# Rescheduling of the background modulation jobs for the next layer within the second FFN product

A Trainium2 kernel in Tile, reviewed for correctness before it was run.

## The reference

~~~python
import math
import jax
import jax.numpy as jnp
from jax import lax
import numpy as np
D_MODEL = 1024
BATCH = 1
SEQ = 1024
DEPTH = 2
GRID_W = 64
CTX_LEN = 256
EPS = 1e-6
N_MOD = 6
MLA_HEADS = 4
Q_LORA = 256
KV_LORA = 128
QK_NOPE = 64
QK_ROPE = 32
V_HEAD = 64
MLA_WIDTH = MLA_HEADS * V_HEAD
MLA_SCALE = (QK_NOPE + QK_ROPE) ** -0.5
ROPE_THETA = 10000.0
Q_BLOCK = 128
SC_WIDTH = 256
SC_KERNEL = 3
SSD_HEADS = 8
SSD_HEAD_DIM = 64
SSD_WIDTH = SSD_HEADS * SSD_HEAD_DIM
SSD_GROUPS = 2
SSD_STATE = 64
SSD_CONV = 3
SSD_CHUNK = 128
SSD_GN = SSD_GROUPS * SSD_STATE
SSD_XBC = SSD_WIDTH + 2 * SSD_GN
D_MIX = MLA_WIDTH + SC_WIDTH + SSD_WIDTH
IN_MLA = Q_LORA + KV_LORA + QK_ROPE
IN_SC = 3 * SC_WIDTH
IN_SSD = SSD_WIDTH + SSD_XBC + 2 * SSD_HEADS
D_IN = IN_MLA + IN_SC + IN_SSD
D_FF = 4 * D_MODEL
kernel_name = 'hybrid_mla_shortconv_ssd_dit_block'
def _rms_norm(x, g):
    xf = x.astype(jnp.float32)
    y = xf * lax.rsqrt(jnp.mean(xf * xf, axis=-1, keepdims=True) + EPS)
    return (y * g.astype(jnp.float32)).astype(x.dtype)
def _modulate(h, shift, scale):
    return h * (1 + scale) + shift
def _dwconv(x, w):
    k = w.shape[0]
    return lax.conv_general_dilated(
        x, w[:, None, :].astype(x.dtype), window_strides=(1,),
        padding=[(k // 2, k // 2)], dimension_numbers=('NWC', 'WIO', 'NWC'),
        feature_group_count=x.shape[-1])
def _axial_rope_tables(rows):
    half = QK_ROPE // 2
    inv_freq = ROPE_THETA ** (-jnp.arange(0, half, 2, dtype=jnp.float32) / half)
    row = jnp.repeat(jnp.arange(rows, dtype=jnp.float32), GRID_W)
    col = jnp.tile(jnp.arange(GRID_W, dtype=jnp.float32), rows)
    ang_r = row[:, None] * inv_freq
    ang_c = col[:, None] * inv_freq
    ang = jnp.concatenate([ang_r, ang_r, ang_c, ang_c], axis=-1)
    return jnp.cos(ang), jnp.sin(ang)
def _apply_rope(x, cos, sin):
    xf = x.astype(jnp.float32)
    a, b, c, d = jnp.split(xf, 4, axis=-1)
    rot = jnp.concatenate([-b, a, -d, c], axis=-1)
    return (xf * cos + rot * sin).astype(x.dtype)
def _split_in(u):
    return u[..., :IN_MLA], u[..., IN_MLA:IN_MLA + IN_SC], u[..., IN_MLA + IN_SC:]
def _mla_kv(u, kv_g, w_ukv, rope):
    b, l, _ = u.shape
    ckv = _rms_norm(u[..., Q_LORA:Q_LORA + KV_LORA], kv_g)
    kv = (ckv @ w_ukv).reshape(b, l, MLA_HEADS, QK_NOPE + V_HEAD)
    k_nope, v = kv[..., :QK_NOPE], kv[..., QK_NOPE:]
    k_rope = u[..., Q_LORA + KV_LORA:]
    if rope is not None:
        k_rope = _apply_rope(k_rope, rope[0], rope[1])
    k_rope = jnp.broadcast_to(k_rope[:, :, None, :], (b, l, MLA_HEADS, QK_ROPE))
    return jnp.concatenate([k_nope, k_rope], axis=-1), v
def _mla_q(u, q_g, w_uq, rope):
    b, l, _ = u.shape
    cq = _rms_norm(u[..., :Q_LORA], q_g)
    q = (cq @ w_uq).reshape(b, l, MLA_HEADS, QK_NOPE + QK_ROPE)
    if rope is not None:
        q_rope = _apply_rope(q[..., QK_NOPE:], rope[0][:, None, :], rope[1][:, None, :])
        q = jnp.concatenate([q[..., :QK_NOPE], q_rope], axis=-1)
    return q
def _softmax_attend(q, k, v):
    s = jnp.einsum('bqhd,bkhd->bhqk', q, k).astype(jnp.float32) * MLA_SCALE
    p = jax.nn.softmax(s, axis=-1).astype(v.dtype)
    return jnp.einsum('bhqk,bkhd->bqhd', p, v)
def _blocked_attention(q, k, v):
    b, l, h, d = q.shape
    nb = l // Q_BLOCK
    qb = q.reshape(b, nb, Q_BLOCK, h, d).transpose(1, 0, 2, 3, 4)
    o = lax.map(lambda qi: _softmax_attend(qi, k, v), qb)
    return o.transpose(1, 0, 2, 3, 4).reshape(b, l, h * V_HEAD)
def _short_conv(u, w):
    gate_b, gate_c, val = jnp.split(u, 3, axis=-1)
    return gate_b * _dwconv(gate_c * val, w)
def _segsum_exp(cs):
    t = cs.shape[-1]
    diff = cs[..., :, None] - cs[..., None, :]
    mask = jnp.tril(jnp.ones((t, t), dtype=bool))
    return jnp.exp(jnp.where(mask, diff, -jnp.inf))
def _ssd_chunked(xs, dt, a, bm, cm, h0):
    b, l, h, p = xs.shape
    nc = l // SSD_CHUNK
    rep = h // SSD_GROUPS
    f32 = jnp.float32
    xdt = (xs.astype(f32) * dt[..., None]).reshape(b, nc, SSD_CHUNK, h, p)
    bc = jnp.repeat(bm.astype(f32), rep, axis=2).reshape(b, nc, SSD_CHUNK, h, SSD_STATE)
    cc = jnp.repeat(cm.astype(f32), rep, axis=2).reshape(b, nc, SSD_CHUNK, h, SSD_STATE)
    la = (dt * a).reshape(b, nc, SSD_CHUNK, h).transpose(0, 3, 1, 2)
    cs = jnp.cumsum(la, axis=-1)
    scores = jnp.einsum('bclhn,bcshn->bhcls', cc, bc) * _segsum_exp(cs)
    y_diag = jnp.einsum('bhcls,bcshp->bclhp', scores, xdt)
    decay_states = jnp.exp(cs[..., -1:] - cs).transpose(0, 2, 3, 1)
    states = jnp.einsum('bclhn,bclhp->bchpn', bc, xdt * decay_states[..., None])
    states = jnp.concatenate([h0[:, None], states], axis=1)
    chunk_tot = jnp.pad(cs[..., -1], ((0, 0), (0, 0), (1, 0)))
    decay_chunk = _segsum_exp(jnp.cumsum(chunk_tot, axis=-1))
    new_states = jnp.einsum('bhzc,bchpn->bzhpn', decay_chunk, states)
    state_decay = jnp.exp(cs).transpose(0, 2, 3, 1)[..., None]
    y_off = jnp.einsum('bclhn,bchpn->bclhp', cc, new_states[:, :-1]) * state_decay
    y = (y_diag + y_off).reshape(b, l, h, p)
    return y, new_states[:, -1]
def _ssd_prepare(u, conv_w, conv_b, dt_bias):
    b, l, _ = u.shape
    z = u[..., :SSD_WIDTH]
    xbc = jax.nn.silu(_dwconv(u[..., SSD_WIDTH:SSD_WIDTH + SSD_XBC], conv_w) + conv_b)
    xs = xbc[..., :SSD_WIDTH].reshape(b, l, SSD_HEADS, SSD_HEAD_DIM)
    bm = xbc[..., SSD_WIDTH:SSD_WIDTH + SSD_GN].reshape(b, l, SSD_GROUPS, SSD_STATE)
    cm = xbc[..., SSD_WIDTH + SSD_GN:].reshape(b, l, SSD_GROUPS, SSD_STATE)
    dt_raw = u[..., SSD_WIDTH + SSD_XBC:].reshape(b, l, 2, SSD_HEADS).astype(jnp.float32)
    dt = jax.nn.softplus(dt_raw + dt_bias.astype(jnp.float32))
    return z, xs, bm, cm, dt
def _bidir_ssd(xs, bm, cm, dt, a, h0):
    flip = lambda t: jnp.flip(t, axis=1)
    xs2 = jnp.stack([xs, flip(xs)])
    bm2 = jnp.stack([bm, flip(bm)])
    cm2 = jnp.stack([cm, flip(cm)])
    dt2 = jnp.stack([dt[:, :, 0], flip(dt[:, :, 1])])
    y2, h_final = jax.vmap(_ssd_chunked)(xs2, dt2, a, bm2, cm2, h0)
    return y2[0] + flip(y2[1]), h_final
def _ssd_output(y, xs, z, d_skip, norm_g):
    b, l = z.shape[0], z.shape[1]
    y = (y + d_skip.astype(jnp.float32)[:, None] * xs.astype(jnp.float32)).reshape(b, l, SSD_WIDTH)
    g = (y * jax.nn.silu(z.astype(jnp.float32))).reshape(b, l, SSD_GROUPS, SSD_WIDTH // SSD_GROUPS)
    g = g * lax.rsqrt(jnp.mean(g * g, axis=-1, keepdims=True) + EPS)
    return (g.reshape(b, l, SSD_WIDTH) * norm_g.astype(jnp.float32)).astype(z.dtype)
def _ffn_sublayer(x, shift, scale, gate, p):
    h = _modulate(_rms_norm(x, p['g_pre_ffn']), shift, scale)
    f = jnp.square(jax.nn.relu(h @ p['w_ff1'])) @ p['w_ff2']
    return x + gate * _rms_norm(f, p['g_post_ffn'])
def _layer(x, xc, mod, mod_c, rope, need_ctx, p):
    sh1, sc1, g1, sh2, sc2, g2 = jnp.split(mod[:, None, :], N_MOD, axis=-1)
    csh1, csc1, cg1, csh2, csc2, cg2 = jnp.split(mod_c, N_MOD, axis=-1)
    bsz, lc = xc.shape[0], xc.shape[1]
    h = _modulate(_rms_norm(x, p['g_pre_mix']), sh1, sc1)
    hc = _modulate(_rms_norm(xc, p['g_pre_mix']), csh1, csc1)
    ua, us, um = _split_in(h @ p['w_in'])
    uca, ucs, ucm = _split_in(hc @ p['w_in'])
    k, v = _mla_kv(ua, p['mla_kv_norm'], p['w_ukv'], rope)
    kc, vc = _mla_kv(uca, p['mla_kv_norm'], p['w_ukv'], None)
    q = _mla_q(ua, p['mla_q_norm'], p['w_uq'], rope)
    y_att = _blocked_attention(q, jnp.concatenate([kc, k], axis=1), jnp.concatenate([vc, v], axis=1))
    y_sc = _short_conv(us, p['sc_conv_w'])
    a = -jnp.exp(p['ssd_a_log'].astype(jnp.float32))
    zc, xsc, bmc, cmc, dtc = _ssd_prepare(ucm, p['ssd_conv_w'], p['ssd_conv_b'], p['ssd_dt_bias'])
    z, xs, bm, cm, dt = _ssd_prepare(um, p['ssd_conv_w'], p['ssd_conv_b'], p['ssd_dt_bias'])
    h0 = jnp.zeros((2, bsz, SSD_HEADS, SSD_HEAD_DIM, SSD_STATE), jnp.float32)
    yc_scan, h_ctx = _bidir_ssd(xsc, bmc, cmc, dtc, a, h0)
    y_scan, _ = _bidir_ssd(xs, bm, cm, dt, a, h_ctx)
    y_ssd = _ssd_output(y_scan, xs, z, p['ssd_d'], p['ssd_norm'])
    y = jnp.concatenate([y_att, y_sc, y_ssd], axis=-1) @ p['w_out']
    x = x + g1 * _rms_norm(y, p['g_post_mix'])
    x = _ffn_sublayer(x, sh2, sc2, g2, p)
    if need_ctx:
        qc = _mla_q(uca, p['mla_q_norm'], p['w_uq'], None)
        yc_att = _softmax_attend(qc, kc, vc).reshape(bsz, lc, MLA_WIDTH)
        yc_sc = _short_conv(ucs, p['sc_conv_w'])
        yc_ssd = _ssd_output(yc_scan, xsc, zc, p['ssd_d'], p['ssd_norm'])
        yc = jnp.concatenate([yc_att, yc_sc, yc_ssd], axis=-1) @ p['w_out']
        xc = xc + cg1 * _rms_norm(yc, p['g_post_mix'])
        xc = _ffn_sublayer(xc, csh2, csc2, cg2, p)
    return x, xc
def setup_inputs(seed: int = 0) -> dict:
    key = jax.random.key(seed)
    k = jax.random.split(key, 25)
    f32 = jnp.float32
    L = DEPTH
    def nrm(i, shape, scale):
        return jax.random.normal(k[i], shape, f32) * scale
    def gain(i, shape):
        return 1.0 + 0.1 * jax.random.normal(k[i], shape, f32)
    dt0 = jnp.exp(jax.random.uniform(k[16], (L, 2, SSD_HEADS), f32, math.log(1e-3), math.log(1e-1)))
    return {
        'x': nrm(0, (BATCH, SEQ, D_MODEL), 1.0),
        'c': nrm(1, (BATCH, D_MODEL), 1.0),
        'ctx': nrm(2, (BATCH, CTX_LEN, D_MODEL), 1.0),
        'c_ctx': nrm(3, (D_MODEL,), 1.0),
        'w_mod': nrm(4, (L, D_MODEL, N_MOD * D_MODEL), 0.5 * D_MODEL ** -0.5),
        'b_mod': nrm(5, (L, N_MOD * D_MODEL), 0.02),
        'g_pre_mix': gain(6, (L, D_MODEL)),
        'w_in': nrm(7, (L, D_MODEL, D_IN), D_MODEL ** -0.5),
        'mla_q_norm': gain(8, (L, Q_LORA)),
        'w_uq': nrm(9, (L, Q_LORA, MLA_HEADS * (QK_NOPE + QK_ROPE)), Q_LORA ** -0.5),
        'mla_kv_norm': gain(10, (L, KV_LORA)),
        'w_ukv': nrm(11, (L, KV_LORA, MLA_HEADS * (QK_NOPE + V_HEAD)), KV_LORA ** -0.5),
        'sc_conv_w': nrm(12, (L, SC_KERNEL, SC_WIDTH), SC_KERNEL ** -0.5),
        'ssd_conv_w': nrm(13, (L, SSD_CONV, SSD_XBC), SSD_CONV ** -0.5),
        'ssd_conv_b': nrm(14, (L, SSD_XBC), 0.02),
        'ssd_a_log': jnp.log(jax.random.uniform(k[15], (L, 2, SSD_HEADS), f32, 1.0, 16.0)),
        'ssd_dt_bias': dt0 + jnp.log(-jnp.expm1(-dt0)),
        'ssd_d': gain(17, (L, SSD_HEADS)),
        'ssd_norm': gain(18, (L, SSD_WIDTH)),
        'w_out': nrm(19, (L, D_MIX, D_MODEL), D_MIX ** -0.5),
        'g_post_mix': gain(20, (L, D_MODEL)),
        'g_pre_ffn': gain(21, (L, D_MODEL)),
        'w_ff1': nrm(22, (L, D_MODEL, D_FF), D_MODEL ** -0.5),
        'w_ff2': nrm(23, (L, D_FF, D_MODEL), D_FF ** -0.5),
        'g_post_ffn': gain(24, (L, D_MODEL)),
    }
def reference(x, c, ctx, c_ctx, w_mod, b_mod, g_pre_mix, w_in, mla_q_norm, w_uq, mla_kv_norm, w_ukv,
              sc_conv_w, ssd_conv_w, ssd_conv_b, ssd_a_log, ssd_dt_bias, ssd_d, ssd_norm, w_out,
              g_post_mix, g_pre_ffn, w_ff1, w_ff2, g_post_ffn):
    rows = x.shape[1] // GRID_W
    rope = _axial_rope_tables(rows)
    xc = ctx
    s_lat = jax.nn.silu(c)
    s_ctx = jax.nn.silu(c_ctx)
    for i in range(DEPTH):
        p = {
            'g_pre_mix': g_pre_mix[i], 'w_in': w_in[i],
            'mla_q_norm': mla_q_norm[i], 'w_uq': w_uq[i],
            'mla_kv_norm': mla_kv_norm[i], 'w_ukv': w_ukv[i],
            'sc_conv_w': sc_conv_w[i],
            'ssd_conv_w': ssd_conv_w[i], 'ssd_conv_b': ssd_conv_b[i],
            'ssd_a_log': ssd_a_log[i], 'ssd_dt_bias': ssd_dt_bias[i],
            'ssd_d': ssd_d[i], 'ssd_norm': ssd_norm[i],
            'w_out': w_out[i], 'g_post_mix': g_post_mix[i],
            'g_pre_ffn': g_pre_ffn[i], 'w_ff1': w_ff1[i], 'w_ff2': w_ff2[i],
            'g_post_ffn': g_post_ffn[i],
        }
        mod = s_lat @ w_mod[i] + b_mod[i]
        mod_c = s_ctx @ w_mod[i] + b_mod[i]
        x, xc = _layer(x, xc, mod, mod_c, rope, i < DEPTH - 1, p)
    return x
_drawn_inputs = setup_inputs
def setup_inputs(seed=0):
    import zlib
    import numpy as np
    out = dict(_drawn_inputs(seed))
    spreads = {}
    factors = {'ctx': 7.738,
     'c_ctx': 3.72,
     'mla_q_norm': 8.0,
     'w_uq': 2.956,
     'mla_kv_norm': 8.0,
     'ssd_conv_b': 7.041,
     'ssd_d': 3.321}
    for name, (base, spread) in spreads.items():
        noise = np.random.default_rng([zlib.crc32(name.encode()), seed]).standard_normal(out[name].shape)
        drawn = base * np.exp(spread * noise) if base else spread * noise
        out[name] = jnp.asarray(drawn.astype(out[name].dtype))
    for name, factor in factors.items():
        out[name] = (out[name] * factor).astype(out[name].dtype)
    return out
~~~

## The kernel before

This version passed the check below.

Parts that the change does not touch are left out, as marked.

~~~python
from contextlib import ExitStack
import concourse.bass as bass
import concourse.tile as tile
from concourse import mybir
F32 = mybir.dt.float32
F32R = mybir.dt.float32r
AF = mybir.ActivationFunctionType
ALU = mybir.AluOpType
AX = mybir.AxisListType
BF16 = mybir.dt.bfloat16
PSUM = bass.MemoryType.PSUM
DRAM = bass.MemoryType.DRAM
P = 128
DEPTH = 2
D = 1024
NCTX = 256
NLAT = 1024
T = NCTX + NLAT
NT = T // P
NC_T = NCTX // P
KT = D // P
HEADS = 4
DFF = 4 * D
EPS = 1e-6
SCALE = 96 ** -0.5
WU = 2048
U_XBC, U_SC, U_Z, U_WA, U_OUT, U_FF1, U_FF2, U_END = 0, 3, 6, 8, 10, 14, 30, 46
K_GPM, K_GPF, K_BMOD, K_GQ, K_GKV, K_SCW, K_CW, K_CB, K_NG, K_END = 0, 8, 16, 64, 66, 68, 74, 92, 98, 102
R_GPOST, R_GPOSTF, R_BG1, R_BG2, R_ALOG, R_DTB, R_D, R_END = 0, 1024, 2048, 3072, 4096, 4112, 4128, 4640
C_ID, C_TF, C_TB, C_SGT, C_SLT, C_ONE, C_DEL, C_M, C_SEL, C_MSK, C_END = 0, 128, 256, 384, 512, 640, 768, 772, 776, 1288, 1544
BIG = float(2.0 ** 100)
ATT_ORDER = """Q:0 H4:3 A2:3 S11:1 A3:3 E02:1 L4:3 M:0 E00:1 S10:1 T0:2 E01:1 R11:1 R10:1 G:0 H0:2 S12:1 R12:1 A4:3 T1:2 L0:2
q:0 S00:0 X:3 H1:2 C1:1 Y:3 T2:2 H2:2 Z:3 E11:1 L1:2 A0:2 S01:0 T3:2 R00:0 L2:2 R01:0 A1:2 E10:1 E12:1 N0:1 S02:0 R02:0 C0:0
H3:2 L3:2 T4:2 N1:1"""
def emit(tc, A, depth=DEPTH):
    nc = tc.nc
    es = ExitStack()
    def pool(name, side="left", space=None):
        kw = {} if space is None else {"space": space}
        return tc.tile_pool(name=name, bufs=1, side=side, reuse_waits="tile", **kw)
    cp = es.enter_context(pool("cp"))
    wr = es.enter_context(pool("wr"))
    dp = es.enter_context(tc.tile_pool(name="dp", bufs=1, space=DRAM))
    PS = {}
# ... lines 45 to 50 left out
    def psum(kind):
        return PS["p"].tile([P, 512], F32, tag=kind, name="ps_" + kind, bufs=PS["b"][kind])
# ... lines 53 to 89 left out
    svec = cp.tile([P, KT, 2], F32, name="svec")
    dma(svec, A["cc"])
    cst = cp.tile([P, C_SEL], F32, name="cst")
# ... lines 93 to 95 left out
    expn = cp.tile([P, 4], F32, name="expn")
    nc.vector.memset(expn, -0.5)
    expm = cp.tile([P, 1], F32, name="expm")
    nc.vector.memset(expm, -1.0)
    stmp = cp.tile([P, KT, 2], F32, name="stmp")
# ... lines 101 to 109 left out
    dt = cp.tile([P, NT, 16], F32, name="dt")
    for L in range(depth):
        t_ = cp.tile([P, K_END], F32, name=f"pk{L}")
        dma(t_, A["pk"][L])
        pk.append(t_)
        modc.append([[cp.tile([P, 2, KT], F32, name=f"mod{L}_{s}_{w}") for w in range(2)]
                     for s in range(2)])
        grow.append([[dp.tile([1, D], F32, name=f"g{L}_{s}_{w}") for w in range(2)] for s in range(2)])
    MB = 512
    NB = MB // P
# ... lines 120 to 138 left out
    def mod_half(mp, L, v, half, streams, mb, nk, nb, off=False, pre=False, ab=6):
        h0 = half * mb
        raws = []
        def fetch(k0):
            raws.append(mp.tile([P, nk, mb], F32, tag="raw", name="mraw", bufs=nb))
            tc.keep_in_program_order(nc.sync.dma_start(
                out=raws[-1], in_=A["w_mod"][L, k0 * P:(k0 + nk) * P, v * D + h0:v * D + h0 + mb].rearrange("(k p) c -> p k c", p=P)))
        if pre:
            for i in range(nb):
                fetch(i * nk)
            yield
        accs = {s: mp.tile([P, mb], F32, tag="acc", name="acc", bufs=ab if mb < 512 else 2) for s in streams}
        for k0 in range(0, KT, nk):
# ... lines 152 to 154 left out
            for k in range(nk):
                for s in streams:
                    if s and off:
                        pr = mp.tile([P, mb], F32, tag="pr", name="pr", bufs=2) if k0 + k else accs[s]
# ... lines 159 to 165 left out
        for s in streams:
# ... lines 167 to 171 left out
            rows, rowb = (mp.tile([P, mb], F32, tag="row", name=n_, bufs=2) if mb < 512 else
                          mp.tile([P, nk, mb], F32, tag="raw", name=n_, bufs=nb)[:, 0, :] for n_ in ("mrow", "mrowb"))
# ... lines 174 to 179 left out
    def mod_start(sp_):
        svx = sp_.tile([P, KT, 32], F32, name="svx")
        nc.vector.memset(svx, 0.0)
        copy("v", svx[:, :, 0:2], svec)
        for half in range(2):
            h0 = half * MB
            accs = [sp_.tile([P, MB], F32, tag="acc", name="sacc", bufs=4) for s in range(2)]
            ps = psum("s")
            for q in range(4):
                for v in (1, 0):
                    raw = sp_.tile([P, 2, MB], F32, tag="raw", name="sraw", bufs=8)
# ... lines 191 to 202 left out
            row = sp_.tile([P, MB], F32, tag="acc", name="srow", bufs=4)[0:32]
# ... lines 204 to 210 left out
    bg, late = [], []
    def tick(n=1, defer=False, pre=False):
        for _ in range(n):
            while len(late) > int(defer) - 1 and late:
                next(late.pop(0), None)
            if pre and late:
                next(late[-1], None)
            if bg:
                it = bg.pop(0)()
                next(it)
                late.append(it)
                if not defer:
                    next(late.pop(0), None)
    class WPool:
# ... lines 225 to 228 left out
        def load(self, L, u, eh="a", el="vp", n=WU, raws=None):
            p_, b = self.slots[self.n % len(self.slots)]
            self.n += 1
            hi, lo = (p_.tile([P, WU], F32R, tag="w", name="w" + x_, bufs=b) for x_ in "hl")
# ... lines 233 to 235 left out
        def fetch(L, u, n=WU):
            h = n // 2
            for q in range(2):
                raw = wr.tile([P, WU // 2], F32, tag="raw", name="wraw", bufs=2)
# ... lines 240 to 254 left out
    def norm_tile(p_, xt):
        ss = p_.tile([P, 2], F32, tag="ss", name="ss", bufs=4)
        junk = p_.tile([P, D], BF16, tag="junk", name="junk", bufs=1)
# ... lines 258 to 262 left out
    def prep_k(p_, xns, mc, hi, lo, kinds="t", eng="vp"):
        n = len(xns) * P
        for k in range(KT):
# ... lines 266 to 268 left out
            h32 = p_.tile([P, n], F32, tag="h32", name="h32", bufs=2)
# ... lines 270 to 283 left out
    def h_alloc(h, g, gs):
        i = gs.index(g)
        h[g[0]] = tuple(hps[0 if g in gs[:len(gs) // 2] else 1].tile([P, KT, (g[1] - g[0]) * P], F32R, tag=f"h{i}{x_}", name=f"h{i}{x_}", bufs=1) for x_ in "hl")
    class Strassen:
        ALONE = 7
        def __init__(self, L, pairs, ctx=None):
# ... lines 290 to 294 left out
            self.a7 = [[dp.tile([2, P, self.n2], F32, name=f"a7_{L}_{i}_{g}") for g in range(8)] for i in range(8)]
        def load(self, p_, t, nb, act=False):
            xt = self.x[t] = p_.tile([P, D], F32, tag="x", name="x", bufs=nb)
# ... lines 298 to 302 left out
        def halves(self, pool_, vs):
            for i in vs:
                self.h7[i] = [pool_.tile([P, 4, self.n], F32R, name=f"s{i}{x_}") for x_ in "hl"]
        def slots(self, pool_, k):
            self.ws += [(pool_, f"w7_{len(self.ws) + i}") for i in range(k)]
        def slot(self):
            p_, tag = self.ws[self.wn % len(self.ws)]
            self.wn += 1
            return [p_.tile([P, 512], F32R, tag=tag + x_, name="w" + x_, bufs=1) for x_ in "hl"]
        wn = 0
        def part1(self, p, kinds="tg", act=2):
            L = self.L
            xns = [self.x.pop(t) for t in self.pairs[p]]
            h = self.h32[p] = self.xq.tile([P, KT, 2, P], F32, tag="h32", name="h32", bufs=self.nh)
            mc = modc[L][0][1]
            for k in range(KT):
# ... lines 319 to 322 left out
                o = h[:, k].rearrange("p i t -> p (i t)")
                if act and k % act:
                    nc.scalar.activation(out=o, in_=ps[:, :2 * P], func=AF.Identity, scale=sc_, bias=sh)
                else:
# ... lines 327 to 331 left out
        def parts(self, p, what, alt="p"):
# ... lines 333 to 338 left out
            for w in what:
                if w == "e":
                    s1 = self.s1[p] = self.xq.tile([P, 4, P], F32, tag="s1", name="s1", bufs=self.nh)
# ... lines 342 to 368 left out
        def w1_parts(self, j, out):
            r = [(wr if j % 2 == 0 else self.rw).tile([P, WU // 2], F32, tag="raw", name="fraw", bufs=2) for _ in range(2)]
# ... lines 371 to 393 left out
        def merged(self, j):
            return self.ctx is not None and j >= self.ALONE
        def step1(self, j, w, mid):
            st, n = self.st, self.n
            mg = self.merged(j)
            m = self.n2 if mg else n
            def t_(nm):
                return st.tile([P, self.n2], F32, tag=nm, name=nm, bufs=1)
            def prod(ps, i, first, last_):
                hi, lo = self.h7[i]
                wh, wl = w[i]
                for k in range(4):
                    o = slice(k * P, (k + 1) * P)
                    mm3(ps[:, :n], (wh[:, o], wl[:, o]), (hi[:, k, :], lo[:, k, :]), first and k == 0, last_ and k == 3, not first)
            def cprod(i, c, kh):
                if mg:
                    hh, hl_ = self.hc
                    for k in range(4):
                        o = slice(k * P, (k + 1) * P)
                        mm3(X_[:, c * 256:c * 256 + 256], (w[i][0][:, o], w[i][1][:, o]), (hh[:, 4 * kh + k, :], hl_[:, 4 * kh + k, :]),
                            kh == 0 and k == 0, kh == 1 and k == 3, True)
            def side(x, at):
                if mg:
# ... lines 417 to 420 left out
            A_, B_, C_ = psum("s"), psum("s"), psum("s")
            X_ = psum("t") if mg else None
# ... lines 423 to 455 left out
        def combine(self, j, cs, r11, c12, c21, c22, q, u2, p5):
            def put(i, x):
                eng = nc.gpsimd if j == 15 and cs[0] == 0 else nc.scalar
                eng.dma_start(out=self.a7[i][j // 2][j % 2][:, cs[0]:cs[1]], in_=x)
            if j >= 14:
# ... lines 461 to 467 left out
        def context(self, side):
            halves = [(j, q) for j in range(self.ALONE) for q in range(2)]
            raws = []
            def fetch():
                if halves:
                    j, q = halves.pop(0)
                    r = (self.cw if j % 2 else wr).tile([P, WU // 2], F32, tag="raw", name="craw", bufs=2)
# ... lines 475 to 478 left out
            for j in range(self.ALONE):
                ps = psum("s"), psum("s")
                for kh in range(2):
                    r = raws.pop(0)
                    for c in range(2):
                        for k in range(4):
                            o = slice(c * 512 + k * P, c * 512 + (k + 1) * P)
                            nc.tensor.matmul(ps[c][:, :256], lhsT=r[:, o], rhs=self.hc32[:, 4 * kh + k, :], start=kh == 0 and k == 0,
                                             stop=kh == 1 and k == 3)
                        side(j)
                    fetch()
                ca, cb = (self.co.tile([P, 256], F32, tag=f"c{i}", name="cab", bufs=1) for i in range(2))
                self.relu2(ca, ps[0][:, :256])
                self.relu2(cb, ps[1][:, :256])
                q, u2, p5 = (self.co.tile([P, P], F32, tag="c" + x_, name="c" + x_, bufs=1) for x_ in "qup")
# ... lines 494 to 496 left out
        def op2(self, which, src, el, at=None):
# ... lines 498 to 503 left out
            out = [p_.tile([P, 2, m], F32R, tag=tag + x_, name="wa"[which] + "2" + x_, bufs=1) for x_ in "hl"]
            split(*out, src, "a", el)
            return out
        GRAN = [[0], [1, 2], [3, 4], [5, 6], [7]]
        def quarter(self, r, q):
            for g in self.GRAN[r]:
# ... lines 510 to 512 left out
                x = self.rs[q, g] = p_.tile([P, WU // 2], F32, tag=tag, name="graw", bufs=2)
# ... lines 514 to 516 left out
        def araw(self, i, g):
            raw = self.ar.tile([P, 2, self.n2], F32, tag="ar", name="ar", bufs=2)
            dma(raw, self.a7[i][g].rearrange("j p t -> p j t"))
            return raw
        def second(self, acc, touch):
            np_ = len(self.pairs)
            self.rs = rs = {}
            for r, gs in enumerate(self.GRAN[:-1]):
                first = r == 0
                def prep(i, el):
                    ars = [self.araw(i, g) for g in gs]
                    if first and i in (0, 1, 2, 4):
                        self.quarter(r, {0: 0, 1: 2, 2: 3, 4: 1}[i])
                    elif i == 1:
# ... lines 531 to 549 left out
                for x, i in enumerate(self.ORDER2):
# ... lines 551 to 555 left out
                    for gi in range(len(gs)):
                        for p in range(np_):
                            for jj in range(2):
                                o = slice(p * P, (p + 1) * P)
                                mm3(pss[p], (as_[gi][0][:, jj, o], as_[gi][1][:, jj, o]), (ws[gi][0][:, jj, :], ws[gi][1][:, jj, :]),
                                    gi == 0 and jj == 0, gi == len(gs) - 1 and jj == 1)
                    for p in range(np_):
                        if first:
# ... lines 564 to 584 left out
        def plain(self, ws, as_, p, y):
            o = slice(p * P, (p + 1) * P)
            for c in range(2):
                ps = psum("s")
                for kh in range(2):
                    a, w_ = as_[kh], ws[2 * kh + c]
                    for jj in range(2):
                        mm3(ps, (a[0][:, jj, o], a[1][:, jj, o]), (w_[0][:, jj, :], w_[1][:, jj, :]), kh == 0 and jj == 0,
                            kh == 1 and jj == 1)
                hs = slice(c * 512, (c + 1) * 512)
                tt("v", y[:, hs], ps, y[:, hs], ALU.add)
    for L in range(depth):
# ... lines 597 to 600 left out
        xbcT = dp.tile([6, P, T], F32, name=f"xbcT{L}")
        fd_d = dp.tile([P, 400], F32, name=f"fd{L}")
        sv_s = [dp.tile([2, P, 2, P], F32, name=f"svs{L}_{i}") for i in range((NT + 3) // 4)]
        sv_m = [dp.tile([2, P, P], F32, name=f"svm{L}_{i}") for i in range((NT + 3) // 4)]
        z_d = [dp.tile([P, 512], F32, name=f"z{L}_{t}") for t in range(NT)]
        cu = [dp.tile([4, P, T], F32, name=f"cu{L}_{i}") for i in range(2)]
        xs_d = [dp.tile([P, 640], F32, name=f"xs{L}_{t}") for t in range(NT)]
        hb_d = [dp.tile([P, 256], F32, name=f"hb{L}_{t}") for t in range(NT)]
        hf_d = dp.tile([P, 256], F32, name=f"hf{L}")
        y_att = dp.tile([2, P, T], F32, name=f"yatt{L}")
        y_sc = dp.tile([2, P, T], F32, name=f"ysc{L}")
        x1_d = [dp.tile([P, D], F32, name=f"x1_{L}_{t}") for t in range(NT)]
        x2_d = [None if last else dp.tile([P, D], F32, name=f"x2_{L}_{t}") for t in range(NT)]
        if L == 0:
# ... lines 615 to 622 left out
            H = {}
# ... lines 624 to 629 left out
        def load_x(g):
            xns = []
            for t in range(g[0], g[1]):
                xt = xa.tile([P, D], F32, tag="xt", name="xt", bufs=5)
# ... lines 634 to 649 left out
        tk = ml.tile([P, 2, NLAT // P, 32], F32, name="tk")
# ... lines 651 to 657 left out
        def mla_tile(t):
            c0 = 256 if (last and t < NC_T) else 0
            q0 = c0 // P
            ps = psum("s")
# ... lines 662 to 665 left out
            ua = ml.tile([P, 512], F32, tag="ua", name="ua", bufs=2)
            ms = ml.tile([P, 4], F32, tag="ms", name="ms", bufs=2)
            copy("a", ua[:, c0:416], ps[:, c0:416])
            copy("v", dt[:, t, :], ps[:, 416:432])
            jk = ml.tile([P, 256], BF16, tag="jk", name="jk", bufs=1)
# ... lines 671 to 676 left out
            kr = ml.tile([P, 64], F32, tag="kr", name="kr", bufs=2)
            rep = lambda a_: a_.rearrange("p (h z) -> p h z", h=1).to_broadcast([P, 4, 32])
            dup = ua[:, 384:512].rearrange("p (h z) -> p h z", h=4)
            if t >= NC_T:
# ... lines 681 to 697 left out
            c32 = ml.tile([P, 4, P], F32, tag="c32", name="c32", bufs=1)
            ch = ml.tile([P, 4, P], F32R, tag="ch", name="ch", bufs=2)
            cl = ml.tile([P, 4, P], F32R, tag="cl", name="cl", bufs=2)
# ... lines 701 to 705 left out
        def tmp(name):
            return tp.tile([P, T], F32, tag="tmp", name=name, bufs=4)
# ... lines 708 to 724 left out
        def xbc_gemm(w, u, g):
            for j in range(2):
                f = 2 * u + j
                if last and f == 5 and g[2]:
                    continue
                if f not in xr:
# ... lines 731 to 736 left out
        def xbc_end(u):
            for j in range(2):
                f = 2 * u + j
                raw, acc = xr.pop(f)
                l0 = NCTX if last and f == 5 else 0
                conv_taps(acc, raw, col(K_CW + f), col(K_CW + 12 + f), l0)
                sigmoid(raw[:, l0:], acc[:, l0:])
                tt("p", acc[:, l0:], acc[:, l0:], raw[:, l0:], ALU.mult)
                dma(xbcT[f][:, l0:], acc[:, l0:])
        if L == 0:
# ... lines 747 to 761 left out
            for v in (2, 4, 3, 5):
                for q_ in range(2):
                    bg.append(lambda mp=mp, v=v, q_=q_: mod_half(mp, 0, v, q_, (1, 0) if depth > 1 else (0,), 512, 2, 3, True))
            qe = ExitStack()
            p1 = qe.enter_context(pool("p1", "right"))
# ... lines 767 to 773 left out
        fac = p1.tile([P, 4, NT, 8], F32, name="fac")
        dec = p1.tile([P, NT, 2, 4], F32, name="dec")
        def factors():
            rb = sq.tile([P, 32], F32, name="rb")
            dma(rb, A["rows"][L, :, R_ALOG:R_ALOG + 32].to_broadcast([P, 32]))
            aexp = sq.tile([P, 16], F32, name="aexp")
# ... lines 780 to 782 left out
            m, e, z, s2, h = (sq.tile([P, NT, 16], F32, name="sm_" + n_) for n_ in "mezsh")
# ... lines 784 to 814 left out
            la4 = sq.tile([P, NT, 2, 32], F32, name="la4")
            ln4 = sq.tile([P, NT, 2, 32], F32, name="ln4")
# ... lines 817 to 830 left out
            for cg in range((NT + 3) // 4):
                cs_ = list(range(4 * cg, min(4 * cg + 4, NT)))
                n = len(cs_) * 32
                for d in range(2):
# ... lines 835 to 840 left out
                    hr = sq.tile([P, P], F32R, tag="hr", name="hr", bufs=1)
                    v1 = sq.tile([P, P], F32, tag="v1", name="v1", bufs=1)
# ... lines 843 to 847 left out
                    st = sq.tile([P, P], F32R, tag="st", name="stat", bufs=2)
                    v2 = sq.tile([P, P], F32, tag="v2", name="csv", bufs=2)
# ... lines 850 to 853 left out
        fct = factors()
        tick(defer=True)
        next(fct)
        xbc_end(0)
        for u in (1, 2):
            w = wp.load(L, U_XBC + u)
            for g in groups:
                xbc_gemm(w, u, g)
                if g[0] >= groups[-1][0] or u == 2:
                    next(fct, None)
            tick(defer=True)
            xbc_end(u)
        for _ in fct:
            pass
        hb = {"cur": p1.tile([P, 256], F32, tag="hb", name="hb", bufs=2)}
        nc.gpsimd.memset(hb["cur"], 0.0)
        def back_chunk(c):
            xf = p1.tile([P, 5, P], F32, tag="xf", name="xf", bufs=1)
            dma(xf, xbcT[0:5, :, c * P:(c + 1) * P].rearrange("f p t -> p f t"))
            xt = p1.tile([P, 640], F32, tag="xt", name="xt", bufs=2)
# ... lines 874 to 884 left out
            xw = p1.tile([P, 8, 64], F32, tag="xw", name="xw", bufs=1)
# ... lines 886 to 890 left out
            if c < tok0:
                xw = p1.tile([P, 8, 64], F32, tag="xw", name="xw", bufs=1)
# ... lines 893 to 897 left out
                fs[c] = p1.tile([P, 256], F32, name=f"fs{c}")
                copy("a", fs[c], pf[:, 0:256])
            nx = p1.tile([P, 256], F32, tag="hb", name="hb", bufs=2)
            hv = lambda a_: a_.rearrange("p (h d) -> p h d", h=4)
            tt("p", hv(nx), hv(hb["cur"]), bc(dec[:, c, 1, :], 64), ALU.mult)
            tt("v", nx, ps[:, 0:256], nx, ALU.add)
            hb["cur"] = nx
            if fs and c == 0:
                for b in range(1, tok0):
                    tt("p", hv(fs[0]), hv(fs[0]), bc(dec[:, b, 0, :], 64), ALU.mult)
# ... lines 908 to 910 left out
        def back_tick(n):
            for _ in range(n):
                if back:
                    back_chunk(back.pop(0))
        gsc = [g for g in groups if not (last and g[2])]
        lo_t = tok0 * P
        scw = {}
        for u in range(3):
            w = wp.load(L, U_SC + u)
            for j in range(2):
                i = 2 * u + j
                q = 0 if i < 3 else 1
                tick(defer=True)
                back_tick(2)
                if i in (0, 3):
# ... lines 926 to 943 left out
        back_tick(NT)
        tick(len(bg) + 1)
        if L == 0:
            qe.close()
# ... lines 948 to 955 left out
        wkv = wr.tile([P, WU // 2], F32, tag="raw", name="wkv", bufs=2)[:, 0:512]
        dma(wkv, A["wkv"][L])
        ck = [akv.tile([P, T], F32R, name=f"ck{i}") for i in range(2)]
        for i in range(2):
            dma(ck[i].bitcast(F32), cu[i][2])
        wk = [akv.tile([P, 512], F32R, name=f"wk{i}") for i in range(2)]
        split(wk[0], wk[1], wkv, "v", "v")
        V = [akv.tile([P, HEADS, P], F32R, name=f"V{t}") for t in range(NT)]
# ... lines 964 to 975 left out
        K = {}
        def k_alloc(hp2, p_):
            for e in range(2):
                K[2 * hp2 + e] = [p_.tile([P, T], F32R, name=f"K{hp2}{e}{i}") for i in range(2)]
# ... lines 980 to 995 left out
        wq = [akv.tile([P, 2, 512], F32R, name=f"wq{i}") for i in range(2)]
        vt = list(range(NT))
        with pool("zp", "right") as zp:
            wz = [wp.load(L, U_Z + u) for u in range(2)]
            wqr = wr.tile([P, WU // 2], F32, tag="raw", name="wqr", bufs=2).rearrange("p (k c) -> p k c", k=2)
            dma(wqr, A["wq"][L])
            for t in range(tok0, NT):
# ... lines 1003 to 1007 left out
                sz = (wr.tile([P, WU // 2], F32, tag="raw", name="szr", bufs=2)[:, 0:512] if t > tok0 + 2 else
                      zp.tile([P, 512], F32, tag="sz", name="sz", bufs=1))
# ... lines 1010 to 1012 left out
                for _ in range(2):
                    if vt and t > tok0:
                        v_tile(vt.pop(0))
                if t == tok0 + 2:
# ... lines 1017 to 1029 left out
        fac = sc.tile([P, 4, NT, 8], F32, name="fac")
        dec = sc.tile([P, NT, 2, 4], F32, name="dec")
        dskip = sc.tile([P, 512], F32, name="dskip")
        SS = [sc.tile([P, 2, 2, 2, P], F32R, name=f"SS{i}") for i in range(2)]
        MV = [[sc.tile([P, 4, P], F32R, name=f"MV{b}{d}") for d in range(2)] for b in range(2)]
        CS = {}
# ... lines 1036 to 1039 left out
        def load_csv(p):
            CS[p] = sc.tile([64, 2, P], F32, tag="CS", name="CS", bufs=2)
# ... lines 1042 to 1063 left out
        for q0 in [*range(NCTX, T, 256), *([] if last else [0])]:
            cq[q0] = [ak.tile([P, 2, 256], F32R, name=f"cq{q0}_{i}") for i in range(2)]
            tabs[q0] = ak.tile([P, 2, 256], F32, name=f"tabs{q0}")
# ... lines 1067 to 1070 left out
        class Unit:
# ... lines 1072 to 1076 left out
            def step(self, op, *a):
                nb = len(self.blocks)
                if op in "SRE" and a[1] >= nb:
                    return
                if op in "THLA" and 2 * a[0] >= self.nkt:
                    return
                getattr(self, op)(*a)
# ... lines 1084 to 1089 left out
            def M(self):
                self.q32 = ap_.tile([P, 256], F32, tag="q32", name="q32", bufs=1)
                tt("v", self.q32, self.qps[:, :256], tabs[self.q0][:, self.h % 2, :], ALU.mult)
            def G(self):
                self.qh = ap_.tile([P, 256], F32R, tag="qh", name="qh", bufs=2)
                copy("a", self.qh, self.q32)
            def q(self):
                self.ql = ap_.tile([P, 256], F32R, tag="ql", name="ql", bufs=2)
# ... lines 1098 to 1104 left out
            def R(self, i, b):
                if i not in self.sm:
                    self.sm[i] = ap_.tile([P, 12], F32, tag="sm", name="sm", bufs=6)
# ... lines 1108 to 1114 left out
            def E(self, i, b):
                if i not in self.Pt:
                    self.Pt[i] = ap_.tile([P, T], F32, tag="P", name="P", bufs=4)
# ... lines 1118 to 1133 left out
            def H(self, k):
                ph = ap_.tile([P, 2, 256], F32R, tag="ph", name="ph", bufs=6)
                pl = ap_.tile([P, 2, 256], F32R, tag="pl", name="pl", bufs=6)
# ... lines 1137 to 1150 left out
            def X(self):
                e = self.h % 2
                self.ya = ap_.tile([P, 256], F32, tag="ya", name="ya", bufs=2)
                copy("a", self.ya[64 * e:64 * e + 64], self.av[64 - 64 * e:128 - 64 * e, :256])
            def Y(self):
                e = self.h % 2
                m = slice(64 * e, 64 * e + 64)
                self.yb = ap_.tile([P, 256], F32, tag="yb", name="yb", bufs=2)
# ... lines 1159 to 1203 left out
        def load_g(w, s):
            g = fo.tile([P, D], F32, tag="G", name="G", bufs=1)
            tc.keep_in_program_order(nc.sync.dma_start(out=g, in_=grow[L][s][w].to_broadcast([P, D])))
            return g
        def post_norm(y, xsrc, G, xt=None, r=None, q=None):
            if xt is None:
                xt = fo.tile([P, D], F32, tag="x", name="x", bufs=2)
# ... lines 1211 to 1220 left out
        hf = {"cur": sp.tile([P, 256], F32, tag="hf", name="hf", bufs=3)}
        if tok0:
            dma(hf["cur"], hf_d)
        else:
            nc.gpsimd.memset(hf["cur"], 0.0)
        hv = lambda a_: a_.rearrange("p (h d) -> p h d", h=4)
        ld = {}
        def load1(c):
            xt = sp.tile([P, 640], F32, tag="xt", name="xt", bufs=2)
            dma(xt, xs_d[c])
            BC = sp.tile([P, 2, P], F32, tag="BC", name="BC", bufs=2)
            dma(BC, xbcT[4:6, :, c * P:(c + 1) * P].rearrange("f p t -> p f t"))
            hbk = sp.tile([P, 256], F32, tag="hbk", name="hbk", bufs=2)
            dma(hbk, hb_d[c])
            sz = sp.tile([P, 512], F32, tag="sz", name="sz", bufs=2)
            dma(sz, z_d[c])
            ld[c] = (xt, BC, hbk, sz)
        def fwd_state(c):
            xt = ld[c][0]
            cur = hf["cur"]
            if c < NT - 1:
                xw = sp.tile([P, 8, 64], F32, tag="xw", name="xw", bufs=1)
# ... lines 1243 to 1247 left out
                nx = sp.tile([P, 256], F32, tag="hf", name="hf", bufs=3)
# ... lines 1249 to 1252 left out
        def stage1(c):
            hcur = fwd_state(c)
            xt, BC, hbk, sz = ld.pop(c)
            cb = sp.tile([P, 2, P], F32, tag="cb", name="cb", bufs=1)
# ... lines 1257 to 1261 left out
            E = [sp.tile([P, 8, P], F32, tag=f"E{d}", name="E", bufs=1 + d) for d in range(2)]
# ... lines 1263 to 1280 left out
        def stage2(c):
            xt, hcur, hbk, BC, sz, Mt = st_.pop(c)
            yo = sp.tile([P, 2, 8, 64], F32, tag="yo", name="yo", bufs=2)
# ... lines 1284 to 1294 left out
            u = sp.tile([P, 512], F32, tag="u", name="u", bufs=2)
# ... lines 1296 to 1302 left out
            sm = sp.tile([P, 2, 2], F32, tag="st", name="st", bufs=2)
# ... lines 1304 to 1313 left out
            yn = sp.tile([P, 4, P], F32, tag="yn", name="yn", bufs=1)
            tt("v", yn, ps.rearrange("p (f t) -> p f t", f=4), bc(pk[L][:, K_NG:K_NG + 4], P), ALU.mult)
            yh = op_.tile([P, KT, P], F32R, tag="yh", name="yh", bufs=2)
            yl = op_.tile([P, KT, P], F32R, tag="yl", name="yl", bufs=2)
            split(yh[:, 4:8, :], yl[:, 4:8, :], yn, "a", "p")
            raw = sp.tile([P, 4, P], F32, tag="yr", name="yr", bufs=1)
# ... lines 1320 to 1325 left out
        def stage3(c):
# ... lines 1327 to 1331 left out
            yo = op_.tile([P, D], F32, tag="yo", name="yo", bufs=2)
            ss = fp.tile([P, 2], F32, tag="ss", name="ss", bufs=4)
            s1 = fp.tile([P, 2], F32, tag="ss", name="ss", bufs=4)
            junk = fp.tile([P, D], BF16, tag="junk", name="junk", bufs=1)
# ... lines 1336 to 1347 left out
            dma(x1_d[c], yo)
            if last and c >= NT - 2:
                normed(fp, yo, xt)
                fs.x[c] = xt
# ... lines 1352 to 1374 left out
        def end_tile(y, t, G):
            xt = fo.tile([P, D], F32, tag="x", name="x", bufs=2)
            dma(xt, x1_d[t])
            ss = fp.tile([P, 2], F32, tag="ss", name="ss", bufs=4)
            s1 = fp.tile([P, 2], F32, tag="ss", name="ss", bufs=4)
            junk = fp.tile([P, D], BF16, tag="junk", name="junk", bufs=1)
# ... lines 1381 to 1388 left out
        for c in range(tok0, NT + 2):
            if c < NT:
                stage1(c)
            if c == tok0:
                wout = [[wo.tile([P, WU], F32R, name=f"wo{u}{x_}") for x_ in "hl"] for u in range(4)]
# ... lines 1394 to 1405 left out
            if c == NT:
# ... lines 1407 to 1415 left out
                else:
                    cxe = ExitStack()
                    cp_ = hae.enter_context(pool("hc"))
                    fs.hc = [cp_.tile([P, KT, 256], F32R, name=f"hc{x_}") for x_ in "hl"]
                    fs.cw, fs.co = (cxe.enter_context(pool(n_)) for n_ in ("cw", "co"))
                    fs.hc32 = fs.co.tile([P, KT, 256], F32, name="hc32")
# ... lines 1422 to 1442 left out
            fs.slots(hae.enter_context(pool("w7b", "right")), 4)
            next(w70g)
            for w in "ab":
                for p in range(3):
                    fs.part2(p, w)
            for _ in fs.part1(3):
                pass
            fs.part2(3, "eab")
            for p in range(4):
                fs.part2(p, "c")
            he7.close()
            fs.slots(hae.enter_context(pool("w7c", "right")), 3)
            for _ in w70g:
                pass
        else:
            fs.xq, fs.nh = he7.enter_context(pool("xq")), 2
            for t in fs.mine[0] + fs.mine[1]:
                fs.load(fs.xq, t, 4, True)
            def all_pairs():
                for p in range(4):
                    for _ in fs.part1(p):
                        yield
                    for t in fs.mine[p + 2] if p < 2 else ():
                        fs.load(fs.xq, t, 4, True)
                    yield from fs.parts(p, "eabc", "v")
                he7.close()
                fs.slots(hae.enter_context(pool("w7b", "right")), 6)
            todo = all_pairs()
            calls = [0]
            def side(j):
                calls[0] += 1
                if calls[0] > 3 and not w70:
                    for _ in range(3):
                        next(todo, None)
                if calls[0] == 27:
                    for _ in todo:
                        pass
                    for _ in fs.w1_parts(0, w70):
                        pass
            guard.enter_context(tc.manual_schedule(engines={mybir.EngineType.PE}))
            fs.context(side)
            cxe.close()
            for v in (5, 1, 0):
                for half in range(4):
                    bg.append(lambda v=v, half=half: mod_half(box["mp"], L + 1, v, half, (0,) if v == 5 else (1, 0), 256, 2, 2, pre=True))
        open_psum(s=6, g=1, t=1)
        fs.st = hae.enter_context(pool("st1", "right"))
        if not last:
            box["mp"] = hae.enter_context(pool("mp", "right"))
        w = w70
        for j in range(16):
            nxt = fs.w1(j + 1) if j < 15 else None
            fs.step1(j, w, lambda: tick(defer=2, pre=True) if j >= 6 else None)
            if j in (0, 1, 2, 4) or j >= 13:
                tick(defer=2, pre=True)
            w = nxt
        while late:
            for _ in late.pop(0):
                pass
        hae.close()
        le, re, ye = (ExitStack() for _ in range(3))
        np_ = len(fs.pairs)
        if not last:
            fq = re.enter_context(pool("fq", "right"))
            fq_g = fq.tile([P, D], F32, tag="G", name="G", bufs=1)
            fq_h = [fq.tile([P, 256], F32, tag="h32", name="h32", bufs=2) for _ in range(2)]
        yp1 = re.enter_context(pool("yo1", "right"))
        yo = [None, [yp1.tile([P, D], F32, name=f"yo{p}1") for p in range(np_)]]
        rg = re.enter_context(pool("rg", "right"))
        fs.ar = le.enter_context(pool("ar"))
        la3 = le.enter_context(pool("a3"))
        lac = le.enter_context(pool("ac"))
        acc = {i: [lac.tile([P, 512], F32, name=f"acc{i}_{p}") for p in range(np_)] for i in (0, 5, 6)}
        fs.rw = le.enter_context(pool("rw2"))
        fs.ring2([(rg, "rw3"), (rg, "rw2"), (rg, "rw1"), (rg, "rw0")], [(la3, "a3"), (rg, "ra2"), (rg, "ra1"), (rg, "ra0")])
        for tag, m in (("rw3", 512), ("rw2", 512), ("rw1", 512), ("rw0", 512), ("ra2", fs.n2), ("ra0", fs.n2), ("ra1", fs.n2)):
            for x_ in "hl":
                rg.tile([P, 2, m], F32R, tag=tag + x_, name=tag + x_, bufs=1)
        yp0 = ye.enter_context(pool("yo0", "right"))
        yo[0] = [yp0.tile([P, D], F32, name=f"yo{p}0") for p in range(np_)]
        for p in range(np_):
            for i, (h, c) in ((1, (0, 0)), (2, (0, 1)), (3, (1, 0)), (4, (1, 1))):
                acc.setdefault(i, []).append(yo[h][p][:, c * 512:(c + 1) * 512])
        open_psum(s=7, g=1)
        pin[0] = True
        if not last:
            mp2 = le.enter_context(pool("mp2"))
            for v in (2, 4, 3):
                for half in range(4):
                    bg.append(lambda v=v, half=half: mod_half(mp2, L + 1, v, half, (0,), 256, 2, 2, pre=True, ab=3))
        fs.second(acc, lambda r, x: tick(defer=2, pre=True) if r and x in (0, 1, 3, 4) else None)
        while late:
            for _ in late.pop(0):
                pass
        fs.quarter(4, 1)
        pin[0] = False
        rs = fs.rs
        ws = {}
        as0 = [fs.op2(1, fs.araw(i, 7), "v", at) for i, at in ((0, 1), (1, 2))]
        for x, at in ((0, 1), (2, 2), (3, 3), (1, 0)):
            ws[x] = fs.wput(rs[x, 7], "vpvp"[x], at)
        if last:
            as1 = [fs.op2(1, fs.araw(i, 7), e_, at) for i, e_, at in ((7, "p", 3), (3, "v", 0))]
            G = load_g(1, 0)
            guard.close()
            for h in range(2):
                for p in range(np_):
                    fs.plain(ws, (as0, as1)[h], p, yo[h][p])
                    if not h:
                        fs.combos1(acc, p)
                    end_tile(yo[h][p], fs.pairs[p][h], G)
            le.close()
            ye.close()
            re.close()
            foe.close()
            fe.close()
            break
        as1 = [fs.op2(1, fs.araw(7, 7), "p", 3), None]
        a3r = [wr.tile([P, WU // 2], F32, tag="raw", name="a3r", bufs=2)[:, 0:fs.n2] for _ in range(2)]
        for jj in range(2):
            dma(a3r[jj], fs.a7[3][7][jj])
        le.close()
        he, hps = ExitStack(), []
        hps.append(he.enter_context(pool("ha")))
        HN = {}
        def hn(a, n, p_):
            HN[a] = tuple(p_.tile([P, KT, n * P], F32R, name=f"hn{a}{x_}") for x_ in "hl")
        hn(2, 4, hps[0])
        hn(0, 2, hps[0])
        fo = fq
        f1e = ExitStack()
        fo1 = f1e.enter_context(pool("fo1", "right"))
        xs_ = [0]
        def fin(t, y):
            s = 1 if t < NC_T else 0
            if s not in Gs:
                Gs.clear()
                Gs[s] = load_g(1, s)
            if t < fs.mine[0][1] and t != 1:
                xt = fo1.tile([P, D], F32, tag="x", name="x", bufs=2)
            else:
                xt = rg.tile([P, 2, fs.n2], F32R, tag="ra1" + "hl"[xs_[0] % 2], name="xr", bufs=1).bitcast(F32)
                xt = xt.rearrange("p a b -> p (a b)")[:, 0:D]
                xs_[0] += 1
            post_norm(y, x1_d[t], Gs[s], xt, q=nc.scalar)
            nc.scalar.dma_start(out=x2_d[t], in_=y)
            normed(fp, y, y)
        Gs = {}
        def to_hn(ts, ys):
            a = max(a_ for a_ in HN if a_ <= ts[0])
            sl = slice((ts[0] - a) * P, (ts[-1] - a + 1) * P)
            prep_group(fo, ys, modc[L + 1][1 if a == 0 else 0][0], HN[a][0][:, :, sl], HN[a][1][:, :, sl], "tg", "vq")
        guard.close()
        open_psum(g=2, t=2, s=4)
        def half_end(h, order, as_):
            held = []
            for p in order:
                t, y = fs.pairs[p][h], yo[h][p]
                fs.plain(ws, as_, p, y)
                if not h:
                    fs.combos1(acc, p)
                fin(t, y)
                held.append((t, y))
                if t < NC_T or len(held) == 2:
                    to_hn([t_ for t_, _ in held], [y_ for _, y_ in held])
                    held = []
        half_end(0, (0, 1, 2, 3, 4), as0)
        f1e.close()
        ye.close()
        as1[1] = [rg.tile([P, 2, fs.n2], F32R, tag="ra2" + x_, name="a2" + x_, bufs=1) for x_ in "hl"]
        for jj in range(2):
            split(as1[1][0][:, jj], as1[1][1][:, jj], a3r[jj], "a", "vp"[jj])
        hps.append(he.enter_context(pool("hb")))
        hn(6, 4, hps[1])
        wp = WPool()
        wp.grow(he, "wx", 1)
        wx = wp.load(L + 1, U_XBC)
        half_end(1, (4, 0, 1, 2, 3), as1)
        re.close()
        fe.close()
        wp.grow(he, "wp", 2)
        H = HN
# ... lines 1625 to 1628 left out
def layout(inp, np):
    f = lambda n: np.asarray(inp[n])
    L = DEPTH
    def ktile(w):
# ... lines 1633 to 1683 left out
    colp = np.tile(r(64).astype(np.float32), nrow)
# ... lines 1685 to 1706 left out
def kernel(**inputs):
# ... lines 1708 to 1714 left out
    aps = {n: nc.dram_tensor(n, a.shape, _mybir.dt.from_np(a.dtype), kind="ExternalInput").ap() for n, a in arrays.items()}
    aps["out"] = nc.dram_tensor("out", (NLAT, D), F32, kind="ExternalOutput").ap()
# ... lines 1717 to 1721 left out
~~~

## The change

The twelve jobs that compute the next layer's modulation vectors (`v` in 2, 4, 3, four quarters each) run in the background of `fs.second`. Before, all of them were started in rounds 1 to 3, four per round. The change spreads them over all four rounds, three per round on alternate products. It also adds a plain `tick()` at product 5 of the last round, so that the remaining jobs are retired inside the product instead of after it.

~~~diff
--- before.py
+++ after.py
@@ -1529,9 +1529,9 @@
             mp2 = le.enter_context(pool("mp2"))
             for v in (2, 4, 3):
                 for half in range(4):
                     bg.append(lambda v=v, half=half: mod_half(mp2, L + 1, v, half, (0,), 256, 2, 2, pre=True, ab=3))
-        fs.second(acc, lambda r, x: tick(defer=2, pre=True) if r and x in (0, 1, 3, 4) else None)
+        fs.second(acc, lambda r, x: tick(defer=2, pre=True) if x in ((0, 2, 4) if r else (1, 3, 5)) else tick() if (r, x) == (3, 5) else None)
         while late:
             for _ in late.pop(0):
                 pass
         fs.quarter(4, 1)
~~~

## The check

The check is the build for the chip, then a run in the instruction-level simulator with its race detector on. The run must end, and the outputs must be finite and agree with the reference within bounds. The ways it can end:

A. it passes
B. a data race: two accesses to the same memory (SBUF, PSUM or DRAM) that nothing orders, a PSUM bank conflict among them
C. a semaphore race: a wait that different increments can meet, or an increment or clear that is not ordered with a wait and can change what the wait sees
D. deadlock or hang: instructions wait on each other for ever, whether the build finds the cycle, the simulator stops, or the run times out
E. NaN or inf turns up in an output or on the way
F. wrong values: finite, but they differ from the reference by more than the check allows
G. a read of memory that was never written or still holds another tile's data, or an access out of bounds
H. the build refuses the kernel: no space, an operand or instruction that the hardware rules do not allow, or a check of the builder such as low-precision accumulation
I. the chip stops the program with an error

## The review, before the run

Only the callback passed to `fs.second` changes. The main questions are whether all twelve jobs still start and whether each still runs to its end.

**Starts.** `GRAN[:-1]` gives r = 0..3. The old condition gave 3 × 4 = 12 ticks. The new one gives 3 in round 0 (x = 1, 3, 5) and 3 × 3 in rounds 1 to 3 (x = 0, 2, 4), which is also 12. `bg` holds 3 × 4 = 12 jobs, so every job starts, the last one at (3, 4).

**Steps per job.** With `pre=True`, `mod_half` prefetches and hits the visible `yield`. It then has the ordinary `yield` that every job needs, because `tick` calls `next(it)` without a default. That ordinary yield is in the elided lines, most likely between accumulation and the final `for s in streams:` block. A pre job therefore needs three `next` calls: fetch, accumulate, finish. The deferred tick supplies them as the start `next(it)`, then `next(late[-1], None)` one tick later, then `next(late.pop(0), None)` one tick after that.

**State at the end.** After deferred tick n, `late = [job n-1 (fetched, accumulated), job n (fetched only)]`. After tick 12 at (3, 4) it is [job 11, job 12], and `bg` is empty.

**The added `tick()` at (3, 5).** Here `defer=False`, so `int(defer) - 1` is -1, and `while len(late) > int(defer) - 1 and late:` empties the whole list. Each job gets one `next` from `next(late.pop(0), None)`:
- Job 11 gets its third step and finishes.
- Job 12 gets only its second step. It accumulates, stops at its yield, and is already off the list.

The drain after `fs.second`, `while late: for _ in late.pop(0): pass`, would have run job 12 to its end. It now finds an empty list, and the generator is discarded. This is the place that deserves the least trust.

**What is lost.** Job 12 is `v=3`, `half=3`, `mb=256`, stream 0, layer 1: the FFN shift for channels 768..1023. Its destination should be the shift columns k = 6, 7 of `modc[1][0][1]`. No other visible job writes those columns. `modc` tiles are persistent `cp` tiles with their own names, so the bytes hold no earlier tile's data; they were never written.

**The reader.** In layer 1, `part1` takes `mc = modc[L][0][1]` and applies `sh` for every k, for instance in `nc.scalar.activation(out=o, ..., func=AF.Identity, scale=sc_, bias=sh)`. As the Trainium skill's "ScalarE: Activation LUTs" page says, the bias is added to every element. Memory never written is NaN in the simulator, so `h32` is NaN for k = 6 and 7. These feed the FFN, and the damage reaches every latent output row. The tile is partly written, so it has its slot, and the build has little reason to object.

**Checked and found safe:**
- `acc` in `mp2`: `ab=3` with one stream. At most two are live, because a deferred tick finishes the oldest before the next accumulates.
- `raw`: `nb=2`. The accumulation of job n precedes the prefetch of job n+1, as before. Starting in round 0 changes only the spacing.
- Order on PE: the finishing matmuls still follow program order under `guard`, and `open_psum(s=7, g=1)` precedes `second`.
- Jobs 1 to 11 each get three steps, so the `v=2` and `v=4` results and the first three quarters of `v=3` are complete.
- The abandoned accumulator is written and never read. That makes no wait that cannot be met, and `le.close()` releases the pool.
- Layer 1's own `fs.second`: `bg` and `late` are empty, so the callback does nothing.
- No semaphore, shape or dtype changes. Tile derives the ordering from the accesses.

The remaining doubt is how the unwritten shift is reported: as NaN, or as a read of unwritten memory. NaN fits the simulator's fill better.

A 5%, B 1%, C 1%, D 3%, E 52%, G 31%, F 4%, H 3%, I 0%.

Forecast: E.

## The result

The version read memory that it had not written, or went out of bounds.

~~~text
RuntimeError: Attempt to read data for sbuf tensor mod1_0_1_94 (id: 19) accessed memory that's uninitialized
~~~

## The repair

A later version passed the same check. Against the failing version:

~~~diff
--- before.py
+++ after.py
@@ -1524,19 +1524,19 @@
             for i, (h, c) in ((1, (0, 0)), (2, (0, 1)), (3, (1, 0)), (4, (1, 1))):
                 acc.setdefault(i, []).append(yo[h][p][:, c * 512:(c + 1) * 512])
         open_psum(s=7, g=1)
         pin[0] = True
         if not last:
             mp2 = le.enter_context(pool("mp2"))
             for v in (2, 4, 3):
                 for half in range(4):
                     bg.append(lambda v=v, half=half: mod_half(mp2, L + 1, v, half, (0,), 256, 2, 2, pre=True, ab=3))
-        fs.second(acc, lambda r, x: tick(defer=2, pre=True) if x in ((0, 2, 4) if r else (1, 3, 5)) else tick() if (r, x) == (3, 5) else None)
+        fs.second(acc, lambda r, x: tick(defer=2, pre=True) if x in ((0, 2, 4) if r else (1, 3, 5)) or (r, x) == (3, 5) else None)
         while late:
             for _ in late.pop(0):
                 pass
         fs.quarter(4, 1)
         pin[0] = False
         rs = fs.rs
         ws = {}
         as0 = [fs.op2(1, fs.araw(i, 7), "v", at) for i, at in ((0, 1), (1, 2))]
         for x, at in ((0, 1), (2, 2), (3, 3), (1, 0)):
~~~

## Why

**The fault.** It lies in one branch of the new callback, `else tick() if (r, x) == (3, 5) else None`, together with the drain loop below it.

A modulation job is a generator, and one with `pre=True` needs three `next` calls. With `pre=True` the first one fetches and stops at the visible `yield`. The second stops at a later yield in lines left out. The third runs to the end and emits the closing `for s in streams:` part. The number is bounded by runs. In the version before, every one of these twelve jobs but the last two was dropped from `late` after three calls, and that version passed. In the failing version one job got two calls, and its data was missing.

**The count.** `bg` holds 3 × 4 = 12 jobs. The new condition gives three deferred ticks in each of r = 0..3, so job 12 starts at (3, 4). In a deferred tick with `defer=2`, `while len(late) > int(defer) - 1 and late:` pops only while `len(late) > 1`. The tick then steps the newest job with `next(late[-1], None)` and starts the next. After the twelfth tick, `late` is [job 11 with two calls, job 12 with one call], and `bg` is empty.

At (3, 5) the plain `tick()` has `defer=False`, so the bound is -1 and the loop empties `late`, one `next` per job. Job 11 gets its third call and ends. Job 12 gets its second, stops at its yield, and is already off the list. The loop after `fs.second`, `for _ in late.pop(0): pass`, finds nothing. The end of job 12 is never emitted.

**The message.** Job 12 is `v=3`, `half=3`: the FFN shift of the next layer, latent stream, channels 768 to 1023. The named tensor `mod1_0_1_94` fits `name=f"mod{L}_{s}_{w}"` with L = 1, s = 0, w = 1, that is `modc[1][0][1]`. Layer 1 takes this tile in `part1` through `mc = modc[L][0][1]`. The simulator stopped at a read of its unwritten bytes.

**The repair.** It changes only that branch: (3, 5) now runs `tick(defer=2, pre=True)`. With `bg` empty, job 11 is popped and ends, job 12 gets its second call and stays in `late`. The unchanged drain loop then runs it to the end. This cures the fault, since the missing writes are emitted and the outputs agree with the reference. It also shows that (3, 5) is reached, because otherwise the edit would have no effect.

The respacing `x in ((0, 2, 4) if r else (1, 3, 5))` is the same in the failing and the repaired version, so it does not cause the fault by itself; the old spacing also started job 12 at (3, 4). The `raw` and `acc` slots are untouched as well.

**Not settled.** The message gives neither the columns nor the reading instruction. Columns 6 and 7 and a read in `part1` are inferred from the code. The second yield and the store into the tile are in lines left out.

## On a chip

It would do harm: by the code, no instruction writes that quarter of the shift, so the FFN of layer 1 would use whatever those SBUF bytes held for channels 768 to 1023. The Trainium skill's "ScalarE: Activation LUTs" page says the bias enters every element, so wrong results would be expected. Whether the chip would report anything is not shown. What the bytes would hold on a chip is not shown.

## The review in hindsight

The review named the cause exactly: job 12 gets "only its second step", is off the list, and leaves part of `modc[1][0][1]` unwritten. The step that decided it was working out `int(defer) - 1` as -1 and counting calls for each job.

It chose another letter. The wrong step is "NaN fits the simulator's fill better." That assumes the read goes through and the fill travels on into `h32`. The tool stopped at a read of the tile itself. The review had already established what should have tipped it: the bytes "were never written" and the tile is a direct operand of the reading instruction. With a named tile, a missing write and a direct read, the earliest place to stop is the read. Case G was given 31% against 52% for E.

## What to carry to other kernels

When work is queued as generators, count the `next` calls each one gets by the end. A helper that pops and steps once will drop a job that needs two more steps, and a later drain loop cannot see it. Check this whenever calls with different arguments, such as deferred and plain ticks, are mixed on one queue. A dropped tail can show up far away, at a reader of the tile it should have filled, and the simulator may stop at that read before any NaN spreads.
